# A change to a kernel

A Trainium2 kernel in raw Bass for eight cores. Each change is traced through the code before it is run; then its result is given, and at the end why.

## The inputs

From the reference program:

~~~python
D_MODEL = 1024
BATCH = 1
SEQ = 512
DEPTH = 1
CHUNK = 64
Q_BLOCK = 128
D_MIX = D_MODEL
DIFF_HEADS = 4
DIFF_QK_DIM = 64
DIFF_V_DIM = 2 * DIFF_QK_DIM
DIFF_WIDTH = DIFF_HEADS * DIFF_V_DIM
MLA_HEADS = 4
MLA_Q_RANK = 256
MLA_KV_RANK = 128
MLA_NOPE_DIM = 128
MLA_ROPE_DIM = 64
MLA_QK_DIM = MLA_NOPE_DIM + MLA_ROPE_DIM
MLA_V_DIM = 128
MLA_WIDTH = MLA_HEADS * MLA_V_DIM
ROPE_THETA = 10000.0
REL_BUCKETS = 32
REL_MAX_DIST = 128
RMS_EPS = 1e-6
NEG_INF = -1e30
COL_DIFF_Q = DIFF_HEADS * 2 * DIFF_QK_DIM
COL_DIFF_K = DIFF_HEADS * 2 * DIFF_QK_DIM
COL_DIFF_V = DIFF_WIDTH
COL_MLA_CQ = MLA_Q_RANK
COL_MLA_CKV = MLA_KV_RANK
COL_MLA_KR = MLA_ROPE_DIM
COL_GATE = D_MIX
IN_COLS = COL_DIFF_Q + COL_DIFF_K + COL_DIFF_V + COL_MLA_CQ + COL_MLA_CKV + COL_MLA_KR + COL_GATE
ML_HEADS = 4
ML_HEAD_DIM = 256
ML_W = ML_HEADS * ML_HEAD_DIM
ML_CHUNK = 64
SC_W = D_MODEL
CONV_K = 3
SB_HEADS = 16
SB_HEAD_DIM = 64
SB_W = SB_HEADS * SB_HEAD_DIM
SB_BLOCK = 128
N_BRANCH = 3
def setup_inputs(seed=0):
    out = dict(first_inputs(seed))
    for name, value in second_inputs(seed + 1).items():
        if name != "x":
            out[name + "_2"] = value
    return out
def setup_inputs(seed=0):
    import zlib
    import numpy as np
    out = dict(_drawn_inputs(seed))
    spreads = {}
    factors = {'ada_b': 3.335,
     'diff_q_norm': 8.0,
     'diff_k_norm': 6.876,
     'diff_lambda': 4.624,
     'diff_sub_norm': 2.951,
     'mla_q_a_norm': 8.0,
     'mla_kv_a_norm': 7.912,
     'mla_q_norm': 8.0,
     'mla_k_norm': 8.0,
     'ml_norm_g_2': 18.099,
     'norm_mlp_g_2': 9.589,
     'norm_final_g_2': 23.374}
    for name, (base, spread) in spreads.items():
        noise = np.random.default_rng([zlib.crc32(name.encode()), seed]).standard_normal(out[name].shape)
        drawn = base * np.exp(spread * noise) if base else spread * noise
        out[name] = __import__('jax').numpy.asarray(drawn.astype(out[name].dtype))
    for name, factor in factors.items():
        out[name] = (out[name] * factor).astype(out[name].dtype)
    return out
~~~

## The kernel

This version passes the check below. Parts that the changes do not touch are left out, as marked.

~~~python
import math
from contextlib import ExitStack
import numpy as np
import concourse.bass as bass
from concourse import mybir
F32 = mybir.dt.float32
F32R = mybir.dt.float32r
BF16 = mybir.dt.bfloat16
I32 = mybir.dt.int32
ALU = mybir.AluOpType
ACT = mybir.ActivationFunctionType
AX = mybir.AxisListType.X
P = 128
SEQ = 512
D = 1024
TT = SEQ // P
KT = D // P
HK = 4
CH = 512
N_CORES = 8
OWN = SEQ // N_CORES
# ... lines 22 to 25 left out
SPLIT = 2
# ... lines 27 to 38 left out
MLH, MLD = 4, 256
# ... lines 40 to 54 left out
def shape_constants():
# ... lines 56 to 59 left out
    for j, (_, b) in enumerate(STEPS):
# ... lines 61 to 65 left out
    heads = np.arange(MLH)
    four = np.concatenate([np.eye(MLH), heads[:, None] % 2 == np.arange(2), heads[:, None] // 2 == np.arange(2)], 1)
# ... lines 68 to 72 left out
def core_constants(core):
    at = np.arange(SEQ)
# ... lines 75 to 80 left out
    return {
        "k_mask": mask.reshape(P, 2 * TT * OWN),
        "k_rows": np.broadcast_to(rows.reshape(1, 2 * SEQ), (MLH, 2 * SEQ)),
# ... lines 84 to 88 left out
class Line:
    def __init__(self, eng, sem):
        self.eng, self.sem, self.n = eng, sem, 0
    def mark(self, ins):
        ins.then_inc(self.sem, 1)
        self.n += 1
        return self.n
    def settle(self):
        self.eng.wait_ge(self.sem, self.n)
    def then(self, ins):
        self.mark(ins)
        self.settle()
def chunk_plan(A):
# ... lines 102 to 116 left out
    h, freed = 0, {"act": 0, "dve": 0}
    for c in plan:
        c["first"], h = h, h + c["halves"]
        c["end"] = h
        freed[c["reader"]] += 1
        c["free_at"] = freed[c["reader"]]
# ... lines 123 to 130 left out
def group_plan(A):
# ... lines 132 to 138 left out
    groups += [wide("gsc", w2, GATE_COL + D), wide("gml", w2, GATE_COL), wide("gsb", w2, GATE_COL + 2 * D),
               wide("psc", A["w_sc_proj"], 0), wide("mlv", w2, ML_COL + 2 * D), wide("pml", A["w_ml_proj"], 0),
# ... lines 141 to 144 left out
def build(nc, A, ctx):
    top = [(nc.sbuf_base + 31) // 32 * 32]
    def at(name, shape, dt=F32, offset=None):
        size = (int(np.prod(shape[1:])) * (2 if dt == BF16 else 4) + 31) // 32 * 32
        if offset is None:
            offset = top[0]
            top[0] += size
        assert offset + size <= nc.sbuf_usable_end, (name, offset, size)
        return nc.alloc_sbuf_tensor_at(name, shape, dt, offset=offset)
# ... lines 154 to 163 left out
    w_hi_at = top[0]
    w_hi = [at(f"w_hi{i}", [P, HK, CH], F32R) for i in range(SPLIT)]
    w_lo = [at(f"w_lo{i}", [P, HK, CH], F32R) for i in range(SPLIT)]
# ... lines 167 to 178 left out
    rstd_x = at("rstd_x", [P, TT])
# ... lines 180 to 182 left out
    gate_b = at("gate_b", [1, D], F32, w_hi_at)
# ... lines 184 to 187 left out
    S1 = top[0]
# ... lines 189 to 192 left out
    r = Region(S1)
# ... lines 194 to 232 left out
    bias_first = at("bias_first", [P, 4, SEQ], F32, w_hi_at + 8192 * SPLIT)
# ... lines 234 to 247 left out
    r = Region(S1)
    Hh, Hl = r("h_hi", [P, KT, SEQ], F32R), r("h_lo", [P, KT, SEQ], F32R)
# ... lines 250 to 255 left out
    gf, gx, gF, gM = (r(n, [MLH, SEQ]) for n in ("gf", "gx", "gF", "gM"))
    rows = Region(rows_at)
    gates = [rows(f"sig_{n}", [P, CH]) for n in ("sc", "ml", "sb")]
    conv_at = rows.o
    sc_c, sc_zT = rows("sc_c", [P, CH]), rows("sc_zT", [P, CH])
    assert rows.o <= r.o
    sc_halo = at("sc_halo", [P, GRP * HALO // P], F32, conv_at)
    conv_a, conv_b = (at(f"conv_{n}", [P, KT, OWN], F32, conv_at + 2048 * i) for i, n in enumerate("ab"))
    gf_at = Region(rows_at + 4 * SEQ)
    m_diag, em, em2 = gf_at("m_diag", [MLH, MLH * OWN]), gf_at("em", [MLH, OWN]), gf_at("em2", [MLH, 2 * OWN])
# ... lines 266 to 270 left out
    assert r.o >= conv_at + 2 * 8192
# ... lines 272 to 280 left out
    gcol = r("gcol", [P, TT * MLH])
    den = r("den", [P, 8])
    qt_at = r.o
    qth, qtl = r("qt_hi", [P, KT, MLH * OWN], F32R), r("qt_lo", [P, KT, MLH * OWN], F32R)
    vrow = at("vrow", [MLH, 2, SEQ], F32, rows_at - 8 * SEQ)
    r1 = Region(qt_at)
    r1.o += 4 * D
    gate_row, otmp = r1("gate_row", [P, D]), r1("otmp", [P, 2, CH])
    diag = r1("diag", [P, TT, P])
    sq2 = at("sq2", [P, D], F32, sq2_at)
    assert sq2_at + 4 * D <= rows_at
    wif_at = r.o
    wifh, wifl = r("wif_hi", [P, KT, OWN], F32R), r("wif_lo", [P, KT, OWN], F32R)
    wif = r("wif", [P, KT, 8])
    d_ml = at("d_ml", [P, TT, MLH * OWN], F32, wif_at)
    r = Region(S1)
    u_ml, uT_ml = r("u_ml", [P, 2, D]), r("uT_ml", [P, KT, 2, P])
    assert r.o <= post
    r = Region(qt_at)
    p_ml, p_rs = r("p_ml", [P, TT, MLH * OWN]), r("p_rs", [P, TT, MLH * OWN])
    sp_w_at = r.o
    r = Region(qt_at)
    y_ml, y_sb = r("y_ml", [P, KT, OWN]), r("y_sb", [P, KT, OWN])
    ml_h_at = r.o
    ml_h, ml_sq = r("ml_h", [P, 2, MLD]), r("ml_sq", [P, 2, MLD])
    r = Region(w_hi_at)
    sp_at = r.o
    sp_f, sp_h = r("sp_f", [P, TT, CH]), r("sp_h", [P, TT, CH], F32R)
    sp_l = at("sp_l", [P, TT, CH], F32R, sp_at)
    sp_w = at("sp_w", [P, TT, CH], F32, sp_w_at)
    mT = at("mergedT", [P, KT, OWN], F32, sbq_at)
    h2T = at("h2T", [P, KT, OWN], F32, sbq_at + 2048)
    fin = at("fin", [P, CH], F32, mlo_at)
    uT = at("uT", [P, 4 * KT, OWN], F32, qt_at)
    g_row = at("g_row", [P, CH], F32, sp_w_at + 4096)
    sq_own = at("sq_own", [P, CH], F32, ml_h_at)
    u_st = [at(f"u_stage{i}", [P, CH], F32, sp_w_at + 2048 * i) for i in range(2)]
    psum = nc.alloc_psum_tensor("psum", [P, 8, 512], F32)
    bank = [psum[:, i, :] for i in range(8)]
    bias_d = nc.dram_tensor("bias_scratch", [16, P, SEQ], F32).ap()
    plan, groups = chunk_plan(A), group_plan(A)
    N_HALVES = plan[-1]["end"]
    pieces = [src for _, sources in groups for src in sources]
    piece_at, n = {}, 0
    for name, sources in groups:
        piece_at[name] = n
        n += len(sources)
    n_pieces = {name: len(sources) for name, sources in groups}
    def used_after(name):
        return piece_at[name] + n_pieces[name]
# ... lines 331 to 336 left out
    first_kv = [("half", e_end), ("half", e_end + 1)]
    own_fills = [("piece", i) for i in range(len(pieces))]
    n = 2 * N_PIECES
    fills += own_fills[:n - 2] + first_kv[:1] + own_fills[n - 2:n] + first_kv[1:]
    for h, count in zip(range(e_end + SPLIT, N_HALVES + SPLIT), (4, 4, 4, 4, 4, 8, 6, 2)):
        fills += own_fills[n:n + count]
        n += count
        if h < N_HALVES:
            fills.append(("half", h))
    fills += own_fills[n:]
    fill_of = {f: n for n, f in enumerate(fills)}
    slot_buf, slot_from = list(raw), [0] * RAW
    def slots(name, offset, *from_pieces):
        count = len(from_pieces)
        for i, piece in enumerate(from_pieces):
            slot_buf.append(at(f"slot_{name}{i}", [P, HK * CH], F32, offset + 8192 * i))
            slot_from.append(fill_of["piece", piece])
        return range(len(slot_buf) - count, len(slot_buf))
# ... lines 355 to 361 stand in the diff
    OVER_K = slots("k", post, piece_at["up0"] + 3, piece_at["up1"])
    W_HI = slots("w_hi", w_hi_at, piece_at["up1"] + 3, piece_at["down0"])
    OVER_PE = slots("pe", pe_at, N_PIECES)
    OVER_V = slots("v", post + 8192 * 2, piece_at["down0"] + 1, piece_at["down0"] + 2)
    BEFORE_H = (*OVER_U, *OVER_UT, *H_END)
    fill_slot, fill_count, last_in = [], [], {}
    for n in range(len(fills)):
        slot = min((i for i in range(len(slot_buf)) if slot_from[i] <= n), key=lambda i: last_in.get(i, i - 100))
        if fills[n][0] == "piece" and fills[n][1] < N_PIECES:
            slot = BEFORE_H[fills[n][1]]
        last_in[slot] = n
        fill_slot.append(slot)
        fill_count.append(fill_slot.count(slot))
    prev_fill = [next((m for m in range(n - 1, -1, -1) if fill_slot[m] == fill_slot[n]), None) for n in range(len(fills))]
    def chunks(*names):
# ... lines 377 to 383 left out
    KV = chunks("sbk", "sbk", "sbv", "sbv")
    assert len(seen) == len(plan)
    for i, c in enumerate(plan):
        c["banks"] = [4 * (i % 2) + j for j in range(4)]
        c["prev"] = plan[i - 2] if i >= 2 else None
    for i, c in enumerate(KV):
        c["banks"] = [4, 5, 6, 7]
        c["prev"] = KV[i - 1] if i else E[1]
    SUM, TR = (0, 1), (2, 3)
# ... lines 393 to 399 left out
    hi_ready, lo_ready, half_done = sem("hi_ready"), sem("lo_ready"), sem("half_done")
    freed = {"act": sem("banks_freed_by_act"), "dve": sem("banks_freed_by_dve")}
# ... lines 402 to 434 left out
    S = {}
    def s(name):
        if name not in S:
            S[name] = sem(name)
        return S[name]
    own_norms = []
    @block.sync
    def _(sp):
        def load(dst, src, signal):
            sp.dma_start(dst, src).then_inc(signal, 16)
        load(places[:, :], A["places"], inputs_loaded)
        load(begin[:, :], A["early"], inputs_loaded)
        by_half = [(c, i) for c in plan for i in range(c["halves"])]
        for n, (what, a) in enumerate(fills):
            slot = fill_slot[n]
            early = what == "piece" and a < N_PIECES
            prev = fills[prev_fill[n]] if prev_fill[n] is not None else None
            first = prev is None or slot >= RAW and (prev[0] == "ada" or prev[0] == "piece" and prev[1] < N_PIECES)
            if not first:
                last_what, last_a = prev
                sp.wait_ge({"ada": ada_done, "half": lo_ready, "piece": pieces_used}[last_what], last_a + 1)
                if last_what == "half" and b_end <= last_a < e_end:
                    sp.wait_ge(s("own_out"), 1)
            elif early and slot not in H_END:
                sp.wait_ge(s("d_o"), 16)
                sp.wait_ge(s("m_o"), 16)
            elif early:
                sp.wait_ge(s("tr2_low"), 4)
                sp.wait_ge(s("tr2_high"), 4)
            elif slot in (*W_LO, *H_END) and what == "piece":
                sp.wait_ge(half_done, N_HALVES - (slot in (W_LO[0], H_END[0])))
            elif slot in OVER_OWN:
                sp.wait_ge(pieces_used, used_after("gsb" if slot == OVER_OWN[0] else "psc"))
                sp.wait_ge(s("branch_out"), 1)
            elif slot in OVER_PE:
                sp.wait_ge(s("trd"), 20)
# ... lines 471 to 477 stand in the diff
            elif slot in OVER_UT:
                sp.wait_ge(pieces_used, used_after("mlv"))
            elif slot in OVER_K:
                sp.wait_ge(s("sb_z"), len(SB_UNITS))
            elif slot in W_HI and what == "piece":
                sp.wait_ge(s("sb_r"), len(SB_UNITS))
            elif slot in OVER_V:
                sp.wait_ge(s("sb_pv"), len(SB_UNITS))
            if what == "ada":
                r0, c0 = HK * P * (ADA_ORDER[a] % 2), CH * (ADA_ORDER[a] // 2)
                w, src, k = CH, A["ada_w"][r0:r0 + HK * P, c0:c0 + CH].rearrange("(k p) n -> p k n", p=P), HK
            elif what == "half":
                c, i = by_half[a]
                w, src, k = c["ncols"], half_source(c, i), HK
            else:
                src = pieces[a]
                k, w = src.shape[1], src.shape[2]
            dst = slot_buf[slot][:, 0:k * w].rearrange("p (k n) -> p k n", k=k)
            sp.dma_start(dst, src).then_inc(slot_loaded[slot], 16)
        sp.wait_ge(s("out_ready"), 1)
        for a in range(2):
            sp.dma_start(A["out"][:, CH * a:CH * a + CH], fin[OWN * a:OWN * a + OWN, :]).then_inc(s("out_stored"), 16)
        sp.wait_ge(s("out_stored"), 32)
    ncols_of = [c["ncols"] for c in plan for _ in range(c["halves"])]
    @block.gpsimd
    def _(pool):
        line = Line(pool, pool_line)
        lo_n = [b_end]
        def lo_upto(n):
            while lo_n[0] < min(n, N_HALVES):
# ... lines 508 to 512 left out
                pool.tensor_tensor(w_lo[h % SPLIT][:, :, 0:w],
                                   slot_buf[fill_slot[fill_of["half", h]]][:, 0:HK * w].rearrange("p (k n) -> p k n", k=HK),
                                   w_hi[h % SPLIT][:, :, 0:w].bitcast(F32), ALU.subtract).then_inc(lo_ready, 1)
# ... lines 516 to 542 left out
        pool.wait_ge(half_done, B[-1]["end"])
# ... lines 544 to 546 left out
        for a in range(N_SS, N_ADA):
# ... lines 548 to 555 left out
            line.settle()
# ... lines 557 to 576 left out
        lo_upto(N_HALVES)
# ... lines 578 to 582 left out
    def _(pe):
        def gemm(c, xh, xl, ready=None, before_bank=None, bank_done=None):
            if c["prev"] is not None:
                pe.wait_ge(freed[c["prev"]["reader"]], c["prev"]["free_at"])
            kind, w = c["kind"], c["ncols"]
            for i in range(c["halves"]):
                h = c["first"] + i
                pe.wait_ge(lo_ready, h + 1)
                wh, wl = w_hi[h % SPLIT], w_lo[h % SPLIT]
                for j in range(c["tiles"] if kind == "T" else w // P):
                    out = bank[c["banks"][j]][:, 0:w] if kind == "T" else bank[c["banks"][j]][:, :]
                    if before_bank is not None:
                        before_bank(i, j)
                    for k in range(HK):
                        kk = (c["halves"] - 1 - i if c["reverse"] else i) * HK + k
                        if j == 0 and ready is not None:
                            pe.wait_ge(ready[0], ready[1] + kk + 1)
                        for a, (ww, xx) in enumerate(((wh, xh), (wh, xl), (wl, xh))):
                            if kind == "T":
                                lhs, rhs = xx[:, kk, j * P:(j + 1) * P], ww[:, k, 0:w]
                            else:
                                lhs, rhs = ww[:, k, j * P:(j + 1) * P], xx[:, kk, :]
                            last = pe.matmul(out, lhs, rhs, start=(i == 0 and k == 0 and a == 0),
                                             stop=(i == c["halves"] - 1 and k == HK - 1 and a == 2))
                    if bank_done is not None and i == c["halves"] - 1 and j < c["tiles"] - 1:
                        last.then_inc(bank_done, 1)
                last.then_inc(half_done, 1)
        ORDER = (range(HK), range(HK, KT))
        def normed_transposes(last_chunk, done):
            for tiles, features in ((range(TT - 2), ORDER[::-1]), ((TT - 2,), ORDER)):
                for t in tiles:
                    pe.wait_ge(s("diag_ready"), t + 2)
                for half in features:
                    if H_BANK[half[0]] in last_chunk["banks"]:
                        pe.wait_ge(freed["dve"], last_chunk["free_at"])
# ... lines 618 to 691 left out
        def latent_transposes():
            pe.wait_ge(freed["act"], B[0]["free_at"])
# ... lines 694 to 696 left out
        def latent_products(t, side, prev):
# ... lines 698 to 701 left out
            pe.wait_ge(freed["act"], prev["free_at"])
# ... lines 703 to 730 left out
        def beside_queries(i, j):
            if (i, j) == (0, 1):
                pe.wait_ge(freed["act"], B[0]["free_at"])
# ... lines 734 to 744 left out
        gemm(B[0], H1h, H1l, ready=(s("h1_lo"), 0), before_bank=beside_latents)
        gemm(B[1], H1h, H1l, before_bank=beside_queries)
        pe.wait_ge(s("latT_ready"), 3)
        gemm(B[2], H1h, H1l, before_bank=beside_keys)
        pe.wait_ge(s("lat_out"), 2)
        gemm(B[3], H1h, H1l, before_bank=lambda i, j: j == 2 and latent_products(2 + i, 0, B[2]))
        pe.wait_ge(s("lat_out"), 4)
        gemm(B[4], H1h, H1l)
        gemm(B[5], H1h, H1l)
        pe.wait_ge(freed["act"], B[4]["free_at"])
# ... lines 755 to 757 left out
        for f, (src, ready) in enumerate(((dq, 2), (dk, 3))):
# ... lines 759 to 761 left out
            pe.wait_ge(freed["act"], B[5]["free_at"])
# ... lines 763 to 843 left out
        for a in range(2):
# ... lines 845 to 854 left out
            for n, k in enumerate(MIXED_ORDER[:-1]):
# ... lines 856 to 862 left out
        def own(k):
# ... lines 864 to 866 left out
        def by_head(w, k):
            v = w[:, k, :].rearrange("p (q a n) -> p a q n", q=2, a=2)
            return [v[:, a, :, :] for a in range(2)]
        def own_product(name, x, b, start=True, stop=True, mid=None):
            for i in range(N_PIECES):
                own_piece(name, i, x, b, halves, start, stop)
                if mid is not None and i == 1:
                    mid()
        def piece_of(name, i):
            a = piece_at[name] + i
# ... lines 877 to 879 left out
        def own_piece(name, i, x, b, moving=halves, start=True, stop=True, done=1):
            w = piece_of(name, i)
            for k in range(PIECE_K):
                for a, m in enumerate(moving(w, k)):
                    out = bank[b][OWN * a:OWN * a + OWN, :]
                    if moving is by_head:
                        out = out.rearrange("p (q n) -> p q n", q=2)
                    last = pe.matmul(out, x(PIECE_K * i + k), m, start=start and i == 0 and k == 0,
                                     stop=stop and i == N_PIECES - 1 and k == PIECE_K - 1, skip_group_check=True)
            if done:
                last.then_inc(pieces_used, done)
        def conv_piece(name, i, b, part):
# ... lines 892 to 898 left out
            own_piece(name, i, own, b)
# ... lines 900 to 903 left out
        def beside_out1(n):
# ... lines 905 to 910 left out
            elif 5 <= n <= 8:
                if n == 5:
                    pe.wait_ge(s("own_h"), 1)
                own_piece("mlq", n - 5, own, OUT_BANK[0])
            elif n >= 9:
                if n == 9:
                    pe.wait_ge(s("act_staged"), 1)
                for i in (n - 9,) if n < 11 else (2, 3):
                    own_piece("sbq", i, own, OUT_BANK[0])
# ... lines 920 to 925 left out
        gemm(E[0], M1h, M1l, before_bank=before_out1)
        pe.wait_ge(s("gate_row"), 1)
        gemm(E[1], M1h, M1l, bank_done=s("out1_rows"), before_bank=lambda i, j: beside_out1(6 + 3 * i + j))
        normed_transposes(E[1], (s("tr3_low"), s("tr3_high")))
        def gate_rows():
            pe.wait_ge(s("wif_ready"), 1)
            n = 0
            for k in range(KT):
                for ww, xx in ((wifh, Hh), (wifh, Hl), (wifl, Hh)):
                    last = pe.matmul(bank[TR[1]][0:OWN, :], ww[:, k, :], xx[:, k, :], start=(n == 0), stop=(n == 3 * KT - 1))
                    n += 1
            last.then_inc(s("ml_products"), 1)
        def key_weights(h):
            w = piece_of("wkT", h)
            for j in range(2):
                for a, m in enumerate(halves(w, j)):
                    last = pe.matmul(bank[SUM[h % 2]][OWN * a:OWN * a + OWN, :], mlqT[:, 2 * h + j, :], m, start=(j == 0),
                                     stop=(j == 1), skip_group_check=True)
            last.then_inc(pieces_used, 1)
        def gate_columns():
            pe.wait_ge(s("ml_stages"), 2)
            cols_bank = bank[TR[0]]
            for t in range(TT):
                pe.transpose(cols_bank[:, MLH * t:MLH * t + MLH], gif[0:MLH, t * P:(t + 1) * P], ident[0:MLH, 0:MLH])
            pe.matmul(cols_bank[:, 64:66], em2[:, :], four[:, 6:8], start=True, stop=True, skip_group_check=True)
            pe.matmul(cols_bank[:, 256:512], ones[0:MLH, :], m_diag[:, :], start=True, stop=True, skip_group_check=True
                      ).then_inc(s("ml_products"), 1)
        def by_conv(k):
# ... lines 954 to 959 left out
        def beside(n):
# ... lines 961 to 966 left out
            elif 5 <= n <= 8:
                if n == 5:
                    pe.wait_ge(s("act_staged"), 5)
                own_piece("mlo", n - 5, own, SUM[0], by_head)
            elif 9 <= n <= 12:
# ... lines 972 to 974 left out
                conv_piece("scc", n - 9, SUM[1], 0)
            elif 13 <= n <= 16:
                if n == 13:
                    pe.wait_ge(s("sigmoids"), 1)
                conv_piece("scu", n - 13, SUM[0], 1)
            elif 17 <= n <= 20:
                if n == 17:
                    pe.wait_ge(s("scc"), 1)
                own_piece("scb", n - 17, own, SUM[1])
            elif 21 <= n <= 22:
                if n == 21:
                    pe.wait_ge(s("sc_zT"), 1)
                for i in range(2):
                    own_piece("gsc", 2 * (n - 21) + i, own, SUM[0])
            elif 23 <= n <= 24:
                if n == 23:
                    pe.wait_ge(s("act_staged"), 7)
                for i in range(2):
                    own_piece("gml", 2 * (n - 23) + i, own, SUM[1])
            elif 25 <= n <= 26:
                if n == 25:
                    pe.wait_ge(s("sigmoids"), 2)
                for i in range(2):
                    own_piece("gsb", 2 * (n - 25) + i, own, SUM[0])
# ... lines 999 to 1016 left out
            elif n == 18:
                pe.wait_ge(s("ml_stages"), 3)
                pe.wait_ge(s("sc_zT"), 1)
                conv_transposed(0)
            elif n == 19:
                pe.wait_ge(s("sc_zT"), 2)
                conv_transposed(1)
            elif n == 22:
                pe.wait_ge(s("act_staged"), 7)
                pe.wait_ge(s("z_F"), 2)
                blocks_transposed(stage[0], TR[1])
        def before_keys(i, j):
            if i == 0:
                pe.wait_ge(s("h_lo"), KT if j else 1)
                if j == 0:
                    pe.wait_ge(s("own_split"), 1)
            beside(4 * i + j)
        gemm(KV[0], Hh, Hl, ready=(s("h_lo"), 0), before_bank=before_keys)
        for c in (1, 2):
# ... lines 1036 to 1042 stand in the diff
                for xx, qq in ((Hh, qth), (Hl, qth), (Hh, qtl)):
                    last = pe.matmul(bank[4 + t // 2][:, 256 * (t % 2):256 * (t % 2) + 256], xx[:, k, t * P:(t + 1) * P],
# ... lines 1045 to 1061 stand in the diff
                    last = pe.matmul(bank[(6, 4)[p] + a][:, :], p_rs[:, t, P * p:P * p + P], X[:, t, CH * a:CH * a + CH],
                                     start=(t == 0), stop=(t == TT - 1))
            if p == 0:
                last.then_inc(s("ml_products"), 1)
        last.then_inc(s("ml_products"), 1)
        pe.wait_ge(s("z_F"), 2)
        for p in range(2):
            for t in range(TT):
                last = pe.matmul(bank[TR[1]][:, p:p + 1], p_ml[:, t, P * p:P * p + P], ones[:, 0:1],
                                 start=(t == 0 and p == 0), stop=(t == TT - 1), skip_group_check=True)
        last.then_inc(s("ml_products"), 1)
        def sb_scores(u):
            hf, tiles = SB_UNITS[u]
            for t in tiles:
                for f in range(4):
                    last = pe.matmul(bank[4 + t][:, f * P:(f + 1) * P], sbk[:, 4 * hf + f, t * P:(t + 1) * P],
                                     sbq[:, 4 * hf + f, :], start=(f == 0), stop=True, skip_group_check=True)
            last.then_inc(s("sb_z"), 1)
        def sb_later_keys(u):
            pe.wait_ge(s("sp_split"), u + 1)
            for t in SB_UNITS[u][1]:
                for t2 in range(t, TT):
                    for part in (sp_h, sp_l):
                        last = pe.matmul(bank[4 + t][:, :], (tri if t2 == t else neg_ones)[:, :], part[:, t2, :],
                                         start=False, stop=True, skip_group_check=True)
            last.then_inc(s("sb_r"), 1)
        def sb_values(u):
            pe.wait_ge(s("sb_att"), u + 1)
            hf, tiles = SB_UNITS[u]
            for t in tiles:
                for f in range(4):
                    for a in range(2):
                        hh = 2 * (4 * hf + f) + a
                        last = pe.matmul(bank[TR[0]][SBD * a:SBD * a + SBD, f * OWN:(f + 1) * OWN],
                                         sbv[:, t, hh * SBD:(hh + 1) * SBD],
# ... lines 1097 to 1106 stand in the diff
                    last = pe.transpose(bank[TR[r % 2]][:, (2 * f + p) * P:(2 * f + p + 1) * P],
                                        u_ml[:, p, (2 * r + f) * P:(2 * r + f + 1) * P], ident[:, :])
            last.then_inc(s("tiles_transposed"), 1)
        def value_piece(i):
            pe.wait_ge(s("uT_dve"), i + 1)
            w = piece_of("mlv", i)
            for j in range(PIECE_K):
                k = PIECE_K * i + j
                for p in range(2):
                    for a in range(2):
                        hh = 2 * p + a
                        last = pe.matmul(bank[SUM[0]][OWN * a:OWN * a + OWN, MLD * p:MLD * p + MLD],
# ... lines 1119 to 1133 stand in the diff
        sb_later_keys(0)
        value_piece(2)
        value_piece(3)
        sb_later_keys(1)
        pe.wait_ge(s("sb_exp"), 1)
        sb_scores(2)
        sb_values(0)
        pe.wait_ge(s("sb_exp"), 2)
        sb_scores(3)
        pe.wait_ge(s("dve_staged"), 1)
        blocks_transposed(stage[0], TR[1])
        sb_values(1)
        def by_merged(k):
            return mT[:, k, :]
        def merged_transposed(c, b):
# ... lines 1149 to 1164 left out
        pe.wait_ge(s("branch_out"), 2)
        own_piece("pml", 0, by_ml, SUM[0])
        own_piece("pml", 1, by_ml, SUM[0])
        sb_later_keys(2)
        own_piece("pml", 2, by_ml, SUM[0])
        own_piece("pml", 3, by_ml, SUM[0])
# ... lines 1171 to 1173 left out
        for i in range(2):
            column_half("psb", i, by_sb, SUM[1], 0)
# ... lines 1176 to 1178 left out
        for i in range(2, N_PIECES):
            last = column_half("psb", i, by_sb, SUM[1], 0)
# ... lines 1181 to 1187 left out
        own_piece("out2", 0, by_merged, SUM[0])
        pe.wait_ge(s("merged"), 4)
        merged_transposed(1, TR[0])
        own_piece("out2", 2, by_merged, SUM[0], done=0)
        pe.wait_ge(s("act_by_feature"), 5)
        own_piece("out2", 1, by_merged, SUM[0], done=2)
        own_piece("out2", 3, by_merged, SUM[0])
# ... lines 1195 to 1201 left out
        def up(g, mid=None):
            if g >= 2:
                pe.wait_ge(s("u_relu"), g - 1)
            own_product(f"up{g}", lambda k: h2T[:, k, :], SUM[g % 2], mid=mid)
# ... lines 1206 to 1223 left out
    def _(act):
        line = Line(act, act_line)
        def wait_chunk(c):
            act.wait_ge(half_done, c["end"])
        def weights_hi(h):
            w, fill = ncols_of[h], fill_of["half", h]
            act.wait_ge(*loaded(fill))
            if h >= SPLIT:
                act.wait_ge(half_done, h - SPLIT + 1)
            act.activation(w_hi[h % SPLIT][:, :, 0:w], slot_buf[fill_slot[fill]][:, 0:HK * w].rearrange("p (k n) -> p k n", k=HK),
                           ACT.Copy).then_inc(hi_ready, 1)
        def evac(c, j, dst, func=ACT.Copy, scale=1.0, src=None):
            b = bank[c["banks"][j]][:, 0:c["ncols"]] if src is None else src
            ins = act.activation(dst, b, func, scale=scale)
            if j == 3:
                ins.then_inc(freed["act"], 1)
            return ins
        def norm_hi(dst, done, hi_sem, scales, order=range(KT), banks=range(KT), own=None):
            for f in order:
                act.wait_ge(done[f // 4], f % 4 + 1)
                ins = act.activation(dst[:, f, 0:PAST], bank[banks[f]][:, 0:PAST], ACT.Copy, scale=scales(f))
                if own is not None:
                    ins = act.activation(own[:, f, :], bank[banks[f]][:, PAST:], ACT.Copy, scale=scales(f))
# ... lines 1247 to 1317 left out
        for c in B:
# ... lines 1319 to 1344 left out
            if c is B[-1]:
                act.wait_ge(half_done, c["end"] - 1)
# ... lines 1347 to 1435 left out
        norm_hi(Hh, (s("tr3_low"), s("tr3_high")), s("h_hi"), lambda f: col("mix_g", f), banks=H_BANK)
        def keys_out(i):
            wait_chunk(KV[i])
            for j in range(4):
                evac(KV[i], j, sbk[:, 4 * i + j, :])
        def values_out(i):
            wait_chunk(KV[2 + i])
            for t in range(TT):
                evac(KV[2 + i], t, sbv[:, t, CH * i:CH * i + CH])
        def key_weights_out(h):
            act.wait_ge(pieces_used, piece_at["wkT"] + h + 1)
            if h:
                act.wait_ge(s("blocks_transposed"), h + 1)
            act.activation(stage[h % 2][:, :], bank[SUM[h % 2]][:, :], ACT.Copy).then_inc(s("act_staged"), 1)
# ... lines 1450 to 1461 left out
        act.wait_ge(s("ml_products"), 1)
# ... lines 1463 to 1482 left out
        act.wait_ge(s("ml_stages"), 1)
        act.activation(em[:, :], gx[:, OWN0:], ACT.Exp, scale=-1.0).then_inc(s("em"), 1)
        act.wait_ge(pieces_used, used_after("mlo"))
        act.activation(mlo[:, :], bank[SUM[0]][:, :], ACT.Sigmoid).then_inc(s("sigmoids"), 1)
        act.wait_ge(pieces_used, used_after("scc"))
        act.wait_ge(s("ml_products"), 2)
        act.activation(sc_c[:, :], bank[SUM[1]][:, :], ACT.Copy).then_inc(s("scc"), 1)
        act.wait_ge(s("ml_stages"), 3)
        act.activation(d_ml[:, :, :], d_ml[:, :, :], ACT.Exp).then_inc(s("ml_decays"), 1)
        keys_out(1)
        act.wait_ge(pieces_used, used_after("scb"))
        act.wait_ge(s("blocks_transposed"), 5)
        act.activation(stage[0][:, :], bank[SUM[1]][:, :], ACT.Copy).then_inc(s("act_staged"), 1)
        def gate_out(name, b, dst):
            act.wait_ge(pieces_used, used_after(name))
            act.activation(dst[:, :], bank[b][:, :], ACT.Sigmoid).then_inc(s("sigmoids"), 1)
        gate_out("gsc", SUM[0], gates[0])
        act.wait_ge(s("blocks_transposed"), 3 + MLH)
        act.activation(by_feature(scb[:, :, :]), both_halves(TR[1]), ACT.Copy).then_inc(s("act_by_feature"), 1)
        values_out(0)
# ... lines 1503 to 1509 stand in the diff
            t = SB_UNITS[u][1][1]
            return x[:, t:t + 2, :]
        z_all = psum[:, 4:8, :]
        def sb_logs(u):
            act.wait_ge(s("sb_z"), u + 1)
            if u >= 2:
                act.wait_ge(s("sb_r"), 2)
            f = tiles_of(u, sp_f)
            line.then(act.activation(f, tiles_of(u, z_all), ACT.Abs))
            line.then(act.activation(f, f, ACT.Exp, scale=-1.0))
            act.activation(f, f, ACT.Ln, bias=1.0).then_inc(s("sb_ln"), 1)
        def sb_exps(u):
            act.wait_ge(s("sb_r"), u + 1)
            if u >= 2:
                act.wait_ge(s("sb_pv"), u - 1)
# ... lines 1525 to 1542 left out
        for c in range(2):
            act.wait_ge(s("blocks_transposed"), 5 + MLH + c)
# ... lines 1545 to 1550 left out
        def up_out(g):
            act.wait_ge(pieces_used, used_after(f"up{g}"))
            if g >= 2:
                act.wait_ge(s("blocks_transposed"), 7 + MLH + g - 1)
            else:
                act.wait_ge(s("rstd_ready"), own_norms[0])
            act.activation(u_st[g % 2][:, :], bank[SUM[g % 2]][:, :], ACT.Relu, scale=rstd[:, 0:1]).then_inc(s("u_relu"), 1)
        def up_by_feature(g):
            act.wait_ge(s("blocks_transposed"), 7 + MLH + g + 1)
# ... lines 1560 to 1566 left out
    def _(dve):
        line = Line(dve, dve_line)
        hi_n, lo_n = [b_end], [0]
        def lo_upto(n):
            while lo_n[0] < n:
# ... lines 1572 to 1574 left out
                dve.tensor_tensor(w_lo[h % SPLIT][:, :, 0:w],
                                  slot_buf[fill_slot[fill_of["half", h]]][:, 0:HK * w].rearrange("p (k n) -> p k n", k=HK),
                                  w_hi[h % SPLIT][:, :, 0:w].bitcast(F32), ALU.subtract).then_inc(lo_ready, 1)
                lo_n[0] += 1
        def hi_upto(n):
            while hi_n[0] < min(n, N_HALVES):
# ... lines 1581 to 1584 left out
                dve.wait_ge(half_done, h - SPLIT + 1)
                if h == B[-1]["end"]:
                    dve.wait_ge(s("pool_set"), 5)
                dve.tensor_copy(w_hi[h % SPLIT][:, :, 0:w],
                                slot_buf[fill_slot[fill]][:, 0:HK * w].rearrange("p (k n) -> p k n", k=HK)).then_inc(hi_ready, 1)
                hi_n[0] += 1
        def wait_chunk(c):
            hi_upto(c["end"] + SPLIT)
            dve.wait_ge(half_done, c["end"])
# ... lines 1594 to 1597 left out
        def norm_lo(dst, hi, hi_sem, lo_sem, scales, order=range(KT), banks=range(KT), n0=0):
            for n, f in enumerate(order):
# ... lines 1600 to 1614 left out
        for i, (gain, width) in enumerate((("dq", DQK), ("mqn", MQK), ("mqp", MQK))):
            line.mark(dve.tensor_scalar(q_gain[:, i:i + 1], col(gain), -width ** -0.5, None, ALU.mult))
        line.settle()
        line.mark(dve.tensor_scalar(thr[:, :], thr[:, :], col("theta"), col("not_mask"), ALU.add, ALU.mult))
        line.mark(dve.tensor_copy(lim[:, :], lim_i[:, :]))
        line.settle()
# ... lines 1621 to 1630 left out
        line.settle()
# ... lines 1632 to 1650 left out
        def modulation_of(half):
            dve.wait_ge(s("mod_cols"), 2 * half + 2)
            shift, scale = (slice(8 * i + 4 * half, 8 * i + 4 * half + 4) for i in range(2))
            own = slice(4 * half, 4 * half + 4)
# ... lines 1655 to 1657 left out
            line.then(dve.tensor_scalar(scale_cols[:, own], mod[:, scale], 1.0, None, ALU.add))
            line.then(dve.tensor_tensor(scale_cols[:, own], scale_cols[:, own], col("norm_g", own.start, 4), ALU.mult))
# ... lines 1660 to 1685 left out
        line.settle()
# ... lines 1687 to 1692 left out
        line.settle()
# ... lines 1694 to 1701 left out
        def rope(x1, x2):
# ... lines 1703 to 1706 left out
            line.settle()
            line.mark(dve.tensor_tensor(x1, rt[0][:, :, :], rt[1][:, :, :], ALU.subtract))
            line.mark(dve.tensor_tensor(x2, rt[2][:, :, :], rt[3][:, :, :], ALU.add))
            line.settle()
        dve.wait_ge(freed["act"], B[0]["free_at"])
# ... lines 1712 to 1720 left out
        line.settle()
# ... lines 1722 to 1726 left out
        line.settle()
# ... lines 1728 to 1733 left out
        line.settle()
        line.mark(dve.tensor_scalar(turns2[:, :], turns[:, :], 0.25, None, ALU.add))
        line.settle()
# ... lines 1737 to 1754 left out
        dve.wait_ge(freed["act"], B[1]["free_at"])
# ... lines 1756 to 1762 left out
        dve.wait_ge(freed["act"], B[2]["free_at"])
# ... lines 1764 to 1775 left out
        line.settle()
# ... lines 1777 to 1835 left out
        def head_gated(h):
# ... lines 1837 to 1849 left out
            line.settle()
# ... lines 1851 to 1880 left out
        line.settle()
# ... lines 1882 to 1896 left out
        line.settle()
        hi_upto(E[0]["end"] + 1)
        dve.wait_ge(half_done, E[0]["end"])
# ... lines 1900 to 1902 left out
        ins.then_inc(freed["dve"], 1)
# ... lines 1904 to 1906 left out
        line.then(dve.tensor_copy(Hh[:, :, PAST:], h_own[:, :, :]))
        dve.tensor_tensor(Hl[:, :, PAST:], h_own[:, :, :], Hh[:, :, PAST:].bitcast(F32), ALU.subtract).then_inc(s("own_split"), 1)
        for t in range(TT - 1):
            dve.wait_ge(*((s("out1_rows"), t + 1) if t < TT - 2 else (half_done, E[1]["end"])))
# ... lines 1911 to 1917 left out
        dve.engine_nop().then_inc(freed["dve"], 1)
        row_mean(2)
        row_diag(2)
        norm_lo(Hl, Hh, s("h_hi"), s("h_lo"), lambda f: col("mix_g", f), banks=H_BANK)
        hi_upto(E[1]["end"] + SPLIT)
        line.mark(dve.tensor_copy(rstd_x[:, :], rstd[:, 0:TT]))
# ... lines 1924 to 1926 left out
        line.settle()
# ... lines 1928 to 1942 left out
        hi_upto(KV[1]["first"] + 1)
# ... lines 1944 to 1950 left out
        line.then(dve.tensor_tensor(gif[0:MLH, :], gif[0:MLH, :], gF[:, :], ALU.subtract))
        line.then(dve.tensor_tensor(gif[0:MLH, :], gif[0:MLH, :], vrow[:, 1, :], ALU.add))
        line.then(dve.tensor_tensor_scan(gx[:, :], gM[:, :], gif[0:MLH, :], 0.0, ALU.mult, ALU.max))
        line.then(dve.tensor_copy(gM[:, OWN0:], gx[:, OWN0:]))
        dve.tensor_tensor(gx[:, OWN0:], gF[:, OWN0:], gM[:, OWN0:], ALU.add).then_inc(s("ml_stages"), 1)
        for h in range(MLH):
            line.mark(dve.tensor_scalar(m_diag[:, OWN * h:OWN * h + OWN], gM[:, OWN0:], four[:, h:h + 1], None, ALU.mult))
        dve.wait_ge(s("em"), 1)
        line.settle()
# ... lines 1960 to 1963 left out
        ins.then_inc(s("ml_stages"), 1)
        hi_upto(KV[1]["end"])
        def by_head(x):
            return x.rearrange("p (h t) -> p h t", h=MLH)
        cols_bank = bank[TR[0]]
        dve.wait_ge(s("ml_products"), 2)
        line.mark(dve.tensor_copy(den[:, 2:4], cols_bank[:, 64:66]))
        line.then(dve.tensor_copy(gcol[:, :], cols_bank[:, 0:TT * MLH]))
        for t in range(TT):
            line.mark(dve.tensor_tensor(by_head(d_ml[:, t, :]), bc(gcol[:, MLH * t:MLH * t + MLH], MLH, OWN),
                                        by_head(cols_bank[:, 256:512]), ALU.subtract))
        line.settle()
        dve.tensor_scalar(d_ml[:, :, :], d_ml[:, :, :], 0.0, None, ALU.min).then_inc(s("ml_stages"), 1)
        hi_upto(KV[2]["end"])
        dve.wait_ge(pieces_used, used_after("scu"))
        dve.wait_ge(s("scc"), 1)
        dve.tensor_tensor(sc_zT[:, :], bank[SUM[0]][:, :], sc_c[:, :], ALU.mult).then_inc(s("sc_zT"), 1)
# ... lines 1981 to 1986 left out
        dve.wait_ge(s("tiles_transposed"), 2)
        halo_z = bank[TR[1]][:, 0:2 * P].rearrange("p (b q t) -> p q b t", b=2, q=P // HALO)
        dve.tensor_copy(sc_z[:, :, 0:2].rearrange("p (q b) t -> p q b t", b=2), halo_z[:, :, :, HALO - 2:]).then_inc(s("z_F"), 1)
        hi_upto(KV[3]["first"] + 1)
        def mask_of(kind, t, n):
            return own_mask[:, kind, t, :].rearrange("p (o t) -> p o t", o=1).broadcast_to([P, n, OWN])
        dve.wait_ge(s("z_F"), 2)
        tap = lambda i: bc(col("conv", KT * i, KT), KT, OWN)
        line.mark(dve.tensor_tensor(conv_a[:, :, :], sc_z[:, :, 2:OWN + 2], tap(2), ALU.mult))
        line.mark(dve.tensor_tensor(conv_b[:, :, :], sc_z[:, :, 1:OWN + 1], tap(1), ALU.mult))
        line.settle()
        line.then(dve.tensor_tensor(conv_a[:, :, :], conv_a[:, :, :], conv_b[:, :, :], ALU.add))
        line.then(dve.tensor_tensor(conv_b[:, :, :], sc_z[:, :, 0:OWN], tap(0), ALU.mult))
        line.then(dve.tensor_tensor(conv_a[:, :, :], conv_a[:, :, :], conv_b[:, :, :], ALU.add))
        dve.wait_ge(s("act_by_feature"), 3)
# ... lines 2002 to 2022 stand in the diff
            dve.wait_ge(pieces_used, used_after(name))
            dve.wait_ge(s("sigmoids"), 2 + gate)
            if n:
                dve.wait_ge(s("merged"), n)
            product = dve.tensor_tensor(gates[gate][:, :], bank[b][:, :], gates[gate][:, :], ALU.mult)
            if n:
# ... lines 2029 to 2038 stand in the diff
        dve.reciprocal(den[:, 0:2], den[:, 4:6]).then_inc(s("ml_rden"), 1)
        def sums_out(r):
            dve.wait_ge(s("tiles_transposed"), 2 + r + 1)
            for i in range(2):
                f = 2 * r + i
                ins = dve.tensor_scalar(uT_ml[:, f, :, :].rearrange("p q t -> p (q t)"), bank[TR[r % 2]][:, 256 * i:256 * i + 256],
                                        col("mix_g", f), None, ALU.mult)
                if i == 0:
                    line.mark(ins)
            line.settle()
            ins.then_inc(s("uT_dve"), 1)
        z_all = psum[:, 4:8, :]
        def by_query(x):
            return x.rearrange("p (h t) -> p h t", t=OWN)
        def tiles_of(u, x):
            t = SB_UNITS[u][1][1]
            return x[:, t:t + 2, :]
        def sb_softplus(u):
# ... lines 2057 to 2059 left out
            for t in SB_UNITS[u][1]:
                line.mark(dve.tensor_tensor(by_query(sp_f[:, t, :]), by_query(sp_f[:, t, :]), mask_of(0, t, 8), ALU.mult))
            line.settle()
            line.then(dve.tensor_copy(hi, f))
            dve.tensor_tensor(tiles_of(u, sp_l), f, hi.bitcast(F32), ALU.subtract).then_inc(s("sp_split"), 1)
        def sb_weights(u):
            dve.wait_ge(s("sb_exp"), u + 1)
            for n, t in enumerate(SB_UNITS[u][1]):
                ins = dve.scalar_tensor_tensor(by_query(sp_w[:, t, :]), by_query(sp_w[:, t, :]), 1.0, mask_of(0, t, 8),
# ... lines 2069 to 2071 left out
            line.settle()
# ... lines 2073 to 2078 left out
        dve.wait_ge(pieces_used, used_after("mlv"))
        dve.wait_ge(s("sigmoids"), 1)
        for p in range(2):
            ps = slice(MLD * p, MLD * p + MLD)
            ins = dve.scalar_tensor_tensor(ml_h[:, p, :], bank[SUM[0]][:, ps], den[:, p:p + 1], mlo[:, ps], ALU.mult, ALU.mult)
            if p == 0:
                line.mark(ins)
        line.settle()
# ... lines 2087 to 2094 left out
        gated(0, "psc", SUM[1], 0)
        dve.wait_ge(s("blocks_transposed"), 4 + MLH)
# ... lines 2097 to 2103 left out
        line.settle()
        ins.then_inc(s("branch_out"), 1)
# ... lines 2106 to 2108 left out
        gated(1, "pml", SUM[0], 1)
        sb_weights(3)
        for c in range(2):
# ... lines 2112 to 2117 left out
            line.then(dve.tensor_tensor(gates[2][:, cs], bank[(SUM[1], 4)[c]][:, cs], gates[2][:, cs], ALU.mult))
# ... lines 2119 to 2121 left out
        dve.tensor_tensor(x_own[:, :], x_own[:, :], bank[SUM[0]][:, :], ALU.add).then_inc(s("x_row"), 1)
# ... lines 2123 to 2126 left out
        dve.wait_ge(s("blocks_transposed"), 7 + MLH)
# ... lines 2128 to 2142 left out
def kernel(x, c, positions, rel_bias, ada_w, ada_b, norm_g, w_in, diff_q_norm, diff_k_norm, diff_lambda,
# ... lines 2144 to 2159 left out
    b_if[0:MLH, 0], b_if[32:32 + MLH, 0] = f(b_if_2).reshape(8)[:MLH], f(b_if_2).reshape(8)[MLH:]
# ... lines 2161 to 2176 left out
    for core in range(N_CORES):
# ... lines 2178 to 2192 left out
        own = {"x": f(x)[0][order], "cols": pack, "places": places, **masks}
        in_maps.append({**shared, **{"in_" + n: np.ascontiguousarray(a) for n, a in own.items()}})
# ... lines 2195 to 2201 left out
~~~

## The check

Each version is built for the chip and then run in the instruction-level simulator with its race detector on. The run must end, and the outputs must be finite and agree with the reference within bounds. A version can fail by a data race, a semaphore race, a deadlock, NaN or inf, wrong values, a read of memory that it has not written, or a refusal by the build. The simulator fills memory that was never written with NaN and refuses most reads of bytes that still belong to an earlier tile.

## Change 1, to the kernel above

~~~diff
--- before.py
+++ after.py
@@ -355,7 +355,7 @@
     W_LO = slots("w_lo", w_hi_at + 8192 * SPLIT, piece_at["mlv"], piece_at["mlv"] + 3)
     H_END = slots("h_end", S1 + 8192 * 2, piece_at["mlv"] + 1, piece_at["pml"])
     OVER_OWN = slots("own", conv_at, piece_at["mlv"] + 2, piece_at["up0"] + 2)
-    OVER_D = slots("d", wif_at, piece_at["pml"] + 1)
+    OVER_D = slots("d", wif_at, piece_at["pml"] + 3)
     OVER_X = slots("x", S0, piece_at["psb"], piece_at["psb"] + 1)
     OVER_U = slots("u", S1, piece_at["psb"] + 3)
     OVER_UT = slots("uT", S1 + 8192, piece_at["up0"] + 1)
@@ -471,7 +471,7 @@
             elif slot in OVER_D:
                 sp.wait_ge(s("ml_stages"), 4)
             elif slot in OVER_X:
-                sp.wait_ge(s("ml_products"), 5)
+                sp.wait_ge(s("ml_products"), 6)
                 sp.wait_ge(s("x_own"), 32)
             elif slot in OVER_U:
                 sp.wait_ge(s("tiles_transposed"), 6)
@@ -1036,7 +1036,18 @@
             beside(8 * c)
             gemm(KV[c], Hh, Hl, before_bank=lambda i, j: (i, j) != (0, 0) and beside(8 * c + 4 * i + j))
         beside(24)
-        pe.wait_ge(freed["act"], KV[2]["free_at"])
+        beside(25)
+        def beside_values(i, j):
+            if (i, j) > (0, 1):
+                beside(24 + 4 * i + j)
+            if i == 1 and j % 2:
+                if j == 1:
+                    pe.wait_ge(s("branch_out"), 1)
+                    pe.wait_ge(s("sigmoids"), 3)
+                own_piece("psc", j // 2, by_conv, SUM[1])
+        gemm(KV[3], Hh, Hl, before_bank=beside_values)
+        own_piece("psc", 2, by_conv, SUM[1])
+        pe.wait_ge(freed["act"], KV[3]["free_at"])
         for t in range(TT):
             n = 0
             for k in range(KT):
@@ -1045,17 +1056,10 @@
                                      qq[:, k, :], start=(n == 0 and t % 2 == 0), stop=(n == 3 * KT - 1),
                                      skip_group_check=True)
                     n += 1
-        last.then_inc(s("ml_products"), 1)
-        beside(25)
-        pe.wait_ge(s("ml_stages"), 4)
-        gemm(KV[3], Hh, Hl, before_bank=lambda i, j: (i, j) > (0, 1) and beside(24 + 4 * i + j))
-        beside(32)
-        pe.wait_ge(s("branch_out"), 1)
-        pe.wait_ge(s("sigmoids"), 3)
-        for i in range(2):
-            own_piece("psc", i, by_conv, SUM[1])
+            if t % 2:
+                last.then_inc(s("ml_products"), 1)
+        own_piece("psc", 3, by_conv, SUM[1])
         pe.wait_ge(s("ml_stages"), 5)
-        pe.wait_ge(freed["act"], KV[3]["free_at"])
         for p in range(2):
             for a in range(2):
                 for t in range(TT):
@@ -1097,10 +1101,6 @@
                                          sp_w[:, t, (2 * f + a) * OWN:(2 * f + a + 1) * OWN], start=(f == 0 and t == TT - 1),
                                          stop=(t == 0), skip_group_check=True)
             last.then_inc(s("sb_pv"), 1)
-        pe.wait_ge(s("u_act"), 2)
-        sb_scores(0)
-        pe.wait_ge(s("u_dve"), 2)
-        sb_scores(1)
         def sums_transposed(r):
             for f in range(2):
                 for p in range(2):
@@ -1119,15 +1119,17 @@
                                          uT_ml[:, k, p, OWN * a:OWN * a + OWN], w[:, j, MLD * hh:MLD * hh + MLD],
                                          start=(k == 0 and p == 0), stop=(k == KT - 1), skip_group_check=True)
             last.then_inc(pieces_used, 1)
+        pe.wait_ge(s("u_act"), 2)
+        sb_scores(0)
+        pe.wait_ge(s("u_dve"), 2)
         sums_transposed(0)
         pe.wait_ge(s("ml_rden"), 1)
         sums_transposed(1)
-        own_piece("psc", 2, by_conv, SUM[1])
+        sb_scores(1)
         pe.wait_ge(s("uT_dve"), 1)
         sums_transposed(2)
         pe.wait_ge(s("uT_dve"), 2)
         sums_transposed(3)
-        own_piece("psc", 3, by_conv, SUM[1])
         pe.wait_ge(s("sigmoids"), 4)
         value_piece(0)
         value_piece(1)
@@ -1503,7 +1505,7 @@
         gate_out("gml", SUM[1], gates[1])
         gate_out("gsb", SUM[0], gates[2])
         values_out(1)
-        act.wait_ge(s("ml_products"), 4)
+        act.wait_ge(s("ml_products"), 5)
         for a in range(2):
             act.activation(u_ml[:, 0, CH * a:CH * a + CH], bank[6 + a][:, :], ACT.Copy).then_inc(s("u_act"), 1)
         def tiles_of(u, x):
@@ -2002,21 +2004,22 @@
         dve.tensor_tensor(y_sc[:, :, :], conv_a[:, :, :], scb[:, :, :], ALU.mult).then_inc(s("branch_out"), 1)
         hi_upto(N_HALVES)
         dve.wait_ge(s("ml_decays"), 1)
-        dve.wait_ge(s("ml_products"), 3)
         for i in range(2):
+            dve.wait_ge(s("ml_products"), 3 + i)
             ins = dve.tensor_tensor(p_ml[:, 2 * i:2 * i + 2, :], bank[4 + i][:, :].rearrange("p (t n) -> p t n", t=2),
                                     d_ml[:, 2 * i:2 * i + 2, :], ALU.mult)
             if i == 0:
                 line.then(ins)
-        ins.then_inc(s("ml_stages"), 1)
-        dve.wait_ge(s("ml_stages"), 4)
-        for t in range(TT):
-            line.mark(dve.tensor_tensor(by_head(p_ml[:, t, :]), by_head(p_ml[:, t, :]), mask_of(1, t, MLH), ALU.mult))
-        line.settle()
-        for t in range(TT):
-            ins = dve.tensor_scalar(p_rs[:, t, :], p_ml[:, t, :], rstd_x[:, t:t + 1], None, ALU.mult)
-            if t < TT - 1:
-                line.mark(ins)
+            else:
+                ins.then_inc(s("ml_stages"), 1)
+                dve.wait_ge(s("ml_stages"), 4)
+            for t in (2 * i, 2 * i + 1):
+                line.mark(dve.tensor_tensor(by_head(p_ml[:, t, :]), by_head(p_ml[:, t, :]), mask_of(1, t, MLH), ALU.mult))
+            line.settle()
+            for t in (2 * i, 2 * i + 1):
+                ins = dve.tensor_scalar(p_rs[:, t, :], p_ml[:, t, :], rstd_x[:, t:t + 1], None, ALU.mult)
+                if t < TT - 1:
+                    line.mark(ins)
         line.settle()
         ins.then_inc(s("ml_stages"), 1)
         def gated(n, name, b, gate):
@@ -2029,10 +2032,10 @@
                 line.then(product)
                 product = dve.tensor_tensor(gates[0][:, :], gates[0][:, :], gates[gate][:, :], ALU.add)
             product.then_inc(s("merged"), 1)
-        dve.wait_ge(s("ml_products"), 5)
+        dve.wait_ge(s("ml_products"), 6)
         for a in range(2):
             dve.tensor_copy(u_ml[:, 1, CH * a:CH * a + CH], bank[4 + a][:, :]).then_inc(s("u_dve"), 1)
-        dve.wait_ge(s("ml_products"), 6)
+        dve.wait_ge(s("ml_products"), 7)
         line.then(dve.tensor_scalar(den[:, 4:6], bank[TR[1]][:, 0:2], -1.0, None, ALU.mult))
         line.then(dve.tensor_tensor(den[:, 4:6], bank[TR[1]][:, 0:2], den[:, 4:6], ALU.max))
         line.then(dve.tensor_tensor(den[:, 4:6], den[:, 4:6], den[:, 2:4], ALU.max))
~~~

### Trace

1. The diff, hunk by hunk.
 - `OVER_D` (the 8 KiB slot at `wif_at`) becomes available from piece pml+3 instead of pml+1.
 - `OVER_X` waits for `ml_products` 6 instead of 5.
 - PE: `gemm(KV[3])` (banks 4-7) moves in front of the score loop (`Hh`, `Hl`, `qth`, `qtl` into banks 4, 5). `beside(25)` moves up, `beside(32)` goes, and psc pieces 0-3 (bank SUM[1]) move to within and around KV[3]. The scores increment `ml_products` twice.
 - PE: `sb_scores(0)` and `sb_scores(1)` move below the definitions, and psc 2 and 3 leave that place.
 - ACT waits for `ml_products` 5 instead of 4.
 - DVE: products, masks and `p_rs` run per half, and the later waits become 6 and 7.

2. `ml_products` count. `gate_rows` makes 1 and `gate_columns` makes 2. In the score loop `if t % 2: last.then_inc` gives 3 after t=1 and 4 after t=3. The p loop gives 5 and 6, and the denominators give 7. The readers: DVE waits `3 + i` (3, 4) for banks 4 and 5, ACT waits 5 for banks 6 and 7 (p=0), DVE waits 6 for banks 4 and 5 (p=1) and 7 for TR[1], and SP waits 6 for X. All of them match.

3. DVE halves. For i=0, the product of bank 4 goes through `line.then`, masks t=0,1 are marked and settled, and `p_rs` 0,1 are marked. For i=1, the product of bank 5 carries the `ml_stages` increment to 4 and DVE waits for it; masks t=2,3 settle; `p_rs` 2 is marked; `p_rs` 3 carries `ml_stages` 5. The name `ins` is rebound by the inner loop, but at i=1 it is the product again before `then_inc`. `d_ml` has been read entirely when `ml_stages` is 4, so the `OVER_D` wait still holds.

4. PSUM banks. Is bank 4 or 5 overwritten while DVE or ACT still reads it? KV[3] waits for `freed["act"]` at KV[2]'s `free_at`. The scores wait for KV[3]'s `free_at`. The u products (p=0 in 6, 7; p=1 in 4, 5) start after `ml_stages` 5, by which time DVE has read banks 4 and 5. The removed `pe.wait_ge(s("ml_stages"), 4)` protected those banks from KV[3], which now precedes the scores, so its purpose is gone.

5. psc in SUM[1]. Piece 0 is reached at (i,j)=(1,1) after `branch_out` 1 and `sigmoids` 3. Sigmoid 3 is the gml gate, the last printed reader of SUM[1]. gsb finishes at `beside(26)`, at (0,2), so `pieces_used` stays in group order: gsb, psc 0-3, then mlv. psc 2 and 3 follow before any value piece.

6. Can KV[3] deadlock? Its second half needs DVE's `hi_upto(N_HALVES)`, which comes after the y_sc product with `branch_out`. That needs `act_by_feature` 3, fed by the block transposes at `beside(22)`, inside KV[2]. None of it depends on the moved code. What `beside(32)` might do lies partly in lines 999 to 1016, which are left out; the printed branches reach only n=26.

7. Which other waits used KV[3]'s end to stand for the scores' end? The scores read `xx[:, k, t * P:(t + 1) * P]` with xx in `Hh`, `Hl`, `Hh`. Those buffers are `Hh, Hl = r("h_hi", ...), r("h_lo", [P, KT, SEQ], F32R)` from `Region(S1)`. Each is 8 × 512 × 4 = 16384 bytes per partition, so `Hl` occupies S1+16384 to S1+32768.

 The slots over that range are `H_END = slots("h_end", S1 + 8192 * 2, piece_at["mlv"] + 1, piece_at["pml"])`: H_END[0] covers S1+16384 to S1+24576 (`Hl` features 0-3) and H_END[1] covers S1+24576 to S1+32768 (features 4-7). Both lie exactly on `Hl`.

8. What does SP wait for before filling them? An early piece filled each slot first, so for the next piece `first` is true through `prev[0] == "piece" and prev[1] < N_PIECES`. The branch taken is `elif slot in (*W_LO, *H_END) and what == "piece": sp.wait_ge(half_done, N_HALVES - (slot in (W_LO[0], H_END[0])))`. H_END[0] therefore waits for `half_done` N-1 and H_END[1] for N.

 Write N for `N_HALVES`. KV[3]'s halves are the last two, so `half_done` is N-1 after its first half and N at its end. Before the change, the scores stood ahead of KV[3] on the PE queue. The skill's tensor engine page says MATMULs start and complete in program order, so N-1 proved that the scores had finished. After the change, the scores start only after `gemm(KV[3])`, psc 2 and a wait on `freed["act"]`. N-1 and N now come before every read of `Hl` by the scores.

9. Does something else hold SP back? The fills before mlv+1 are psc's pieces and mlv 0. mlv 0 goes to W_LO[0], fresh at that piece, and waits for `half_done` N-1. mlv+1 takes H_END[0], whose last use is an early piece and so the oldest among the eligible slots. The psc fills reuse slots of earlier fills, released by `pieces_used` or `lo_ready`; those releases belong to work before the scores. For pml (H_END[1]), the fills between are mlv+2 (OVER_OWN[0]: gsb used and `branch_out` 1) and mlv+3 (W_LO[1]: `half_done` N). Nothing in that list waits for `ml_products` 3 or 4, and the diff changes none of these conditions. The only slot with a later date is `OVER_D`, which comes after pml.

10. The consequence for the first trip: PE raises `half_done` to N-1 after KV[3]'s first half. SP may then start the DMA of mlv+1, 8 KiB per partition, into `Hl` features 0-3. PE meanwhile runs the second half (features 4-7), then the scores, whose t=0, k=0 matmul reads `Hl[:, 0, 0:128]`. No semaphore orders the DMA with that read in either direction. The same holds for H_END[1] with k = 4-7. If the DMA lands first, the scores also multiply weights in place of the low part of `Hl`, but the unordered access exists whatever the timing.

11. Remaining places. `u_ml` overlays `Hh`'s start; ACT writes it only after `ml_products` 5, past the scores. `OVER_U` and `OVER_UT` wait for later events. `sb_scores(0)` waits for `u_act` 2, and `sb_scores(1)` stands after the `u_dve` 2 wait, so both banks pairs are evacuated first. These places close.

12. Weighing. Counters, banks and piece order were carried over consistently. The wait of the `H_END` slots was not: it still takes the end of KV[3] as the last read of `Hl`, while the scores now read `Hl` afterwards. The fault depends on no left-out arithmetic beyond the region's consecutive layout. The forecast is a data race in SBUF between the piece loads on SP and the score matmuls' reads of `Hl`; wrong values would be a secondary effect.

Verdict before the run: it fails with a data race (chance of passing: 4 in 100).

### Result

The version failed with a data race.

~~~text
RaceCondition: Single-core race (core 0)
READ(h_lo_150) without proper synchronization with prior op WRITE(slot_h_end0_217) that updates slot_loaded7 to 32, but this READ only waited on slot_loaded7 >= 16. The prior op is SDMA packets on HWDGE queue of SP (qSPDynamicHW) engines 0,1,2,3,4,5,6,7,8,9,10,11,12,13,14,15 (#83 on engine 0).
Prior Instruction I-404 :  SP DMACopy wait:S[half_done]>=23 out=[dt.float32@slot_h_end0_217_set:[[2048, 128], [1024, 2], [1, 1024]]] in=[dt.float32@in_w_in_2_set+3411968:[[13320, 128], [1704960, 2], [1, 1024]]] queue=qSPDynamicHW mode=Copy oob_is_err=True cce_op=AluOpType.bypass single_packet=False ant_dge_precooked=True  update:S[slot_loaded7]+=16
Current Instruction I-3470 :  PE Matmult out=[dt.float32@psum_set+2048:[[4096, 128], [1, 256]]] in=[dt.float32r@qt_hi_184_set:[[2048, 128], [1, 256]], dt.float32r@h_lo_150_set:[[4096, 128], [1, 128]]] start_tensor_calc=False stop_tensor_calc=False tile_size=(128, 128) tile_position=(0, 0) 
~~~

## Trying a fix

Steps 8 and 10: `h_lo_150` is `Hl`, `slot_h_end0_217` is mlv+1, released by `half_done` 23, N-1. `H_END` needs `ml_products` 4. Missed twin: `p_ml` and `p_rs` lie over `qth` at `qt_at`, so DVE writing at `ml_products` 3 meets scores t=2,3; it needs 4 too.

~~~diff
--- before.py
+++ after.py
@@ -464,4 +464,6 @@
             elif slot in (*W_LO, *H_END) and what == "piece":
                 sp.wait_ge(half_done, N_HALVES - (slot in (W_LO[0], H_END[0])))
+                if slot in H_END:
+                    sp.wait_ge(s("ml_products"), 4)
             elif slot in OVER_OWN:
                 sp.wait_ge(pieces_used, used_after("gsb" if slot == OVER_OWN[0] else "psc"))
@@ -2005,6 +2007,6 @@
         hi_upto(N_HALVES)
         dve.wait_ge(s("ml_decays"), 1)
+        dve.wait_ge(s("ml_products"), 4)
         for i in range(2):
-            dve.wait_ge(s("ml_products"), 3 + i)
             ins = dve.tensor_tensor(p_ml[:, 2 * i:2 * i + 2, :], bank[4 + i][:, :].rearrange("p (t n) -> p t n", t=2),
                                     d_ml[:, 2 * i:2 * i + 2, :], ALU.mult)
~~~

Count 4 comes from the last score matmul, so the loads over `Hl` and the writes over `qth` follow every score read. The new risk is a deadlock on SP, but the last half and the psc pieces precede mlv+1 in the fills, and the scores need nothing later. Counters and space stay unchanged. Another overlap in left-out lines is the main remaining doubt. Chance of passing: 87 in 100.

The patched version passed the check.

The pass confirms that the patched version ends without a race or deadlock; it was not run on a chip. By the printed lines the patch cures both overlaps, but neither hunk was run alone. The DVE wait gives up the overlap of the first half's products with score tiles 2 and 3, and mlv+2 and mlv+3 queue behind mlv+1's wait. The forecast's fill order rests partly on left-out group lines.

## Why change 1 failed

The Trainium skill's tensor engine page says that matmuls complete in program order. A completion count therefore stands for every matmul in front of it on PE, and for none behind it. Before the change the scores stood in front of `gemm(KV[3], ...)`, which made its halves' counts proof that `Hl` had been read.

The same rule decides a second overlap, which follows from the code and which no run reported. Formerly count 3 of `ml_products` came after all four score tiles, so DVE could write `p_ml` and `p_rs` over `qth`. The change moved that count to follow tile 1.

A chip could be harmed: the skill's architecture page has engines synchronize only through semaphores, so weights may replace `Hl` before the scores read it.

The trace in hindsight. Steps 7 to 10 reached the reported pair; the message settles the slot choice that step 9 inferred.

Step 3 missed the overlap of `p_ml` and `p_rs` with `qth`, so step 12's "Counters, banks and piece order were carried over consistently" is false for count 3. No run isolated that overlap; the patched version orders it with DVE's wait for count 4.

Steps 6 and 9 rest partly on left-out lines, and step 11's bank pairs on the unprinted `SB_UNITS`. No run reported the H_END[1] case in step 10.

To carry over. When a reader is moved behind other work on its engine, or a count is raised before the last of its readers, recheck every wait on that count, every wait, on DMA queues too, that used that work's completion count to stand for the reader's end, and every buffer laid over its operands.
